# A change to a kernel

A Trainium2 kernel in raw Bass. Each change is traced through the code before it is run; then its result is given, and at the end why.

## The inputs

From the reference program:

~~~python
D_MODEL = 1024
BATCH = 1
SEQ = 1024
DEPTH = 1
DEC_BATCH = 1
DEC_SEQ = 256
PAST_LEN = 128
CHUNK = 128
A_WIDTH = 1024
A_GROUPS = 8
A_GROUP_DIM = A_WIDTH // A_GROUPS
N_HEADS = 8
QK_NOPE_DIM = 128
QK_ROPE_DIM = 64
QK_HEAD_DIM = QK_NOPE_DIM + QK_ROPE_DIM
V_HEAD_DIM = 128
Q_LORA_RANK = 256
KV_LORA_RANK = 128
ROPE_THETA = 10000.0
Q_BLOCK = 128
N_EXPERTS = 16
EXPERT_FF = 1024
CAPACITY_FACTOR = 2
NORM_EPS = 1e-6
OFF_UV = 0
OFF_CQ = OFF_UV + 2 * A_WIDTH
OFF_CKV = OFF_CQ + Q_LORA_RANK
OFF_KR = OFF_CKV + KV_LORA_RANK
OFF_GA = OFF_KR + QK_ROPE_DIM
OFF_GB = OFF_GA + D_MODEL
IN_COLS = OFF_GB + D_MODEL
kernel_name = "hybrid_gmlp_mla_ec_encoder"
_drawn_inputs = setup_inputs
def setup_inputs(seed: int = 0) -> dict:
    key = jax.random.key(seed)
    ks = jax.random.split(key, 24)
    def nrm(k, shape, fan_in):
        return jax.random.normal(k, shape, jnp.float32) * (fan_in ** -0.5)
    def gain(k, shape):
        return 1.0 + 0.02 * jax.random.normal(k, shape, jnp.float32)
    L = DEPTH
    return {
        "x_prompt": jax.random.normal(ks[0], (BATCH, SEQ, D_MODEL), jnp.float32),
        "x_sample": jax.random.normal(ks[1], (DEC_BATCH, DEC_SEQ, D_MODEL), jnp.float32),
        "norm1_g": gain(ks[2], (L, D_MODEL)),
        "w_in": nrm(ks[3], (L, D_MODEL, IN_COLS), D_MODEL),
        "v_norm_g": gain(ks[4], (L, A_WIDTH)),
        "w_spatial": nrm(ks[5], (L, A_GROUPS, CHUNK, CHUNK), CHUNK),
        "b_spatial": gain(ks[6], (L, A_GROUPS, CHUNK)),
        "w_a_out": nrm(ks[7], (L, A_WIDTH, D_MODEL), A_WIDTH),
        "q_norm_g": gain(ks[8], (L, Q_LORA_RANK)),
        "w_uq": nrm(ks[9], (L, Q_LORA_RANK, N_HEADS * QK_HEAD_DIM), Q_LORA_RANK),
        "kv_norm_g": gain(ks[10], (L, KV_LORA_RANK)),
        "w_ukv": nrm(ks[11], (L, KV_LORA_RANK, N_HEADS * (QK_NOPE_DIM + V_HEAD_DIM)), KV_LORA_RANK),
        "q_head_g": gain(ks[12], (L, QK_HEAD_DIM)),
        "k_head_g": gain(ks[13], (L, QK_HEAD_DIM)),
        "w_b_out": nrm(ks[14], (L, N_HEADS * V_HEAD_DIM, D_MODEL), N_HEADS * V_HEAD_DIM),
        "w_out": nrm(ks[15], (L, D_MODEL, D_MODEL), D_MODEL),
        "norm2_g": gain(ks[16], (L, D_MODEL)),
        "w_router": nrm(ks[17], (L, D_MODEL, N_EXPERTS), D_MODEL),
        "w_gate": nrm(ks[18], (L, N_EXPERTS, D_MODEL, EXPERT_FF), D_MODEL),
        "w_up": nrm(ks[19], (L, N_EXPERTS, D_MODEL, EXPERT_FF), D_MODEL),
        "w_down": nrm(ks[20], (L, N_EXPERTS, EXPERT_FF, D_MODEL), EXPERT_FF),
    }
def setup_inputs(seed=0):
    import zlib
    import numpy as np
    out = dict(_drawn_inputs(seed))
    spreads = {}
    factors = {'norm1_g': 2.998,
     'v_norm_g': 5.293,
     'b_spatial': 5.695,
     'q_norm_g': 8.0,
     'kv_norm_g': 8.0,
     'q_head_g': 8.0,
     'k_head_g': 8.0,
     'norm2_g': 3.229}
    for name, (base, spread) in spreads.items():
        noise = np.random.default_rng([zlib.crc32(name.encode()), seed]).standard_normal(out[name].shape)
        drawn = base * np.exp(spread * noise) if base else spread * noise
        out[name] = __import__('jax').numpy.asarray(drawn.astype(out[name].dtype))
    for name, factor in factors.items():
        out[name] = (out[name] * factor).astype(out[name].dtype)
    return out
~~~

## The kernel

This version passes the check below. Parts that the changes do not touch are left out, as marked.

~~~python
from contextlib import ExitStack
import concourse.bass as bass
from concourse import mybir
F32 = mybir.dt.float32
F32R = mybir.dt.float32r
U32 = mybir.dt.uint32
ALU = mybir.AluOpType
ACT = mybir.ActivationFunctionType
AX_X = mybir.AxisListType.X
P = 128
D = 1024
KD = D // P
TP, TS = 1024, 256
T = TP + TS
NCH = T // P
NCH_P = TP // P
BLOCKS = [(0, 512), (512, 512), (1024, 256)]
# ... lines 18 to 21 left out
QR, KVR = 256, 128
OFF_CQ = 2 * D
OFF_KR = OFF_CQ + QR + KVR
OFF_GA = OFF_KR + ROPE
EPS = 1e-6
# ... lines 27 to 34 left out
def build(nc, x_p, x_s, norm1_g, w_in, v_norm_g, w_spatial, b_spatial, w_a_out, q_norm_g, w_uq,
# ... lines 36 to 38 left out
    with ctx:
        def sem(name):
            return ctx.enter_context(nc.semaphore(name))
        def sb(stack, name, shape, dt=F32):
            return stack.enter_context(nc.sbuf_tensor(name, shape, dt))
        def f32(ap):
            return ap.bitcast(F32)
# ... lines 46 to 53 left out
        def bank(b, n=BANK, w=1):
            return PS[:, b * BANK:b * BANK + n * w]
        def lin_set(j, b):
            o = 3 * BANK * j + BLOCKS[b][0]
            return PS[:, o:o + BLOCKS[b][1]]
        def lin_all(j):
            return PS[:, 3 * BANK * j:3 * BANK * j + T]
        ident = sb(ctx, "ident", [P, P])
        ones = sb(ctx, "ones", [P, P])
        small = sb(ctx, "small", [P, 256])
        g1c = small[:, 0:8]
        gqn = small[:, 8:10]
        gkvn = small[:, 10:11]
        gq = small[:, 11:12]
        gqr = small[:, 12:13]
# ... lines 69 to 79 stand in the diff
        rq_s = small[:, 106:116]
        rq_r = small[:, 116:126]
        rq = small[:, 126:136]
        mx = small[:, 136:146]
        nmx = small[:, 146:156]
        psumr = small[:, 156:166]
        prec = small[:, 166:176]
        lmx = small[:, 176:186]
        lsum = small[:, 186:196]
        lrec = small[:, 196:206]
        vg = small[:, 206:207]
        gcol_p = small[:, 207:208]
        gcol_s = small[:, 208:209]
        epsc = small[:, 209:210]
        rk_v = small[:, 210:220]
        rk_s = small[:, 220:230]
        rk_r = small[:, 230:240]
        spare = small[:, 240:241]
        w_raw = sb(ctx, "w_raw", [P, 2, KD, P])
        w_hi = sb(ctx, "w_hi", [P, 2, KD, P], F32R)
        w_lo = sb(ctx, "w_lo", [P, 2, KD, P], F32R)
        stg = sb(ctx, "stg", [P, 2, T])
        gt = sb(ctx, "gt", [P, 2, T])
        region_a = 2 * KD * T * 4
        with ExitStack() as s:
            act_hi = sb(s, "act_hi", [P, KD, T], F32R)
            act_lo = sb(s, "act_lo", [P, KD, T], F32R)
            with ExitStack() as s2:
                x_in = sb(s2, "x_in", [P, NCH, D])
                xn = sb(s2, "xn", [P, 2, D])
                htmp = sb(s2, "htmp", [P, 2, KD, P])
            with ExitStack() as s2:
                tab_q = sb(s2, "tab_q", [P, T])
# ... lines 113 to 191 left out
            raw = sb(s, "raw", [P, 4, 2, D])
            ehi = sb(s, "ehi", [P, 3, 2, D], F32R)
            elo = sb(s, "elo", [P, 3, 2, D], F32R)
        h2, h2T = w_raw[:, :, :, :], gt[:, :, 0:D]
        tab_k, sq_v = gt[:, 0, :], gt[:, 1, :]
        ut = gt[:, 0, :]
# ... lines 198 to 204 stand in the diff
            ld_in0 ld_in1 ld_hi ld_lo gt_in0 gt_in1 o_back o_back_last za_in0 za_in1 z_sum
            aw_in aw_hi aw_lo ap_pe ap_act ap_dve krl_pool
            qk_pe mx_dve nm_dve ex_act rc_dve pr_act pr_dve t_pe th_act tl_dve pv_pe ov_act o_st0 o_st1
            x2_in out_pe x2_dve
            r_in rt_pe0 r_ssq r_std r_rec r_h r_t r_hT r_exp r_dve y_out h_out0 h_out1 a_t a_T tk rt_pe rows_s
            e_in0 e_in1 e_in2 e_in3 e_hi e_lo e_pe g_ap g_as u_ap u_as d_ap d_as
           ix_g ix_s gath tx_pe txs_pe xh_act xl_dve xs_dve silu_p silu_s mul_p mul_s th_pe ths_pe hh_act
            hl_dve hs_dve ob_act ob_dve scat passed_pool passed_pe""".split()
        S = {n: sem(n) for n in names}
        credit = {n: 2 for n in """sp_t sp_y sp_m sp_act sp_tok sp_vn aw_lo aw_hi ap_pe ap_act ap_dve
            qk_pe mx_dve nm_dve ex_act rc_dve pr_act pr_dve t_pe th_act tl_dve pv_pe ov_act ld_lo
            z_sum""".split()}
        credit.update(o_st0=32, o_st1=32, sp_stored=32)
        def at(name, n):
            return n + credit.get(name, 0)
        w_in_s = [S["w_in0"], S["w_in1"]]
        stored = [S["stored0"], S["stored1"]]
        x_in_s = [sem(f"x_loaded{n}") for n in range(5)]
        ld_in = [S["ld_in0"], S["ld_in1"]]
        gt_in = [S["gt_in0"], S["gt_in1"]]
        def mm3(pe, out, lh, ll, rh, rl, first, last):
            pe.matmul(out, lh, rh, start=first, stop=False)
            pe.matmul(out, lh, rl, start=False, stop=False)
            return pe.matmul(out, ll, rh, start=False, stop=last)
        w_in_v = w_in.rearrange("(k p) n -> p k n", p=P)
# ... lines 230 to 275 left out
        def _(sp):
            def load_w(g, j, view):
                sp.wait_ge(S["w_lo_s"], g - 1)
                sp.dma_start(w_raw[:, j], view).then_inc(w_in_s[j], 16)
            col = lambda a: a.rearrange("(p o) -> p o", o=1)
# ... lines 281 to 290 stand in the diff
                             (gk, col(k_head_g)[0:NOPE]), (gkr[0:64], col(k_head_g)[NOPE:HEAD]),
                             (gkr[64:96], col(k_head_g)[NOPE + 32:HEAD]),
                             (gkr[96:128], col(k_head_g)[NOPE:NOPE + 32]), (tab_k, rope_cs)):
                sp.dma_start(dst, src, allow_slow_non_contiguous=True).then_inc(S["params"], 16)
            sp.wait_ge(S["w_lo_s"], 1)
            sp.dma_start(w_raw[:, 0], w_in_v[:, :, OFF_CQ + 2 * P:OFF_CQ + 3 * P]).then_inc(w_in_s[0], 16)
            sp.wait_ge(S["w_lo_s"], 2)
# ... lines 298 to 305 stand in the diff
                        load_w(g0 + 2 * i + j, j, w_tile(kind, 2 * i + j))
            for j in range(2):
                sp.wait_ge(stored[j], 16 * KD)
            sp.wait_ge(S["c_dve"], 21)
            with sp.Fori(0, KD) as i:
# ... lines 311 to 317 left out
                sp.dma_start(bb[:], b_spatial[bass.ds(i, 1), :].to_broadcast([P, P])).then_inc(S["sp_bin"], 16)
# ... lines 319 to 322 left out
            for j in range(2):
                sp.dma_start(stg[:, j, :], y_d[j]).then_inc(ld_in[j], 16)
                load_w(G_A + j, j, w_tile("a", j))
            with sp.Fori(1, KD // 2) as i:
                for j in range(2):
                    sp.wait_ge(S["ld_lo"], at("ld_lo", 2 * i + (j - 1)))
                    sp.dma_start(stg[:, j, :], y_d[2 * i + j]).then_inc(ld_in[j], 16)
            for j in range(2):
                sp.dma_start(gt[:, j, :], g_d[j]).then_inc(gt_in[j], 16)
            with sp.Fori(1, KD // 2) as i:
                for j in range(2):
                    load_w(G_A + 2 * i + j, j, w_tile("a", 2 * i + j))
                    sp.wait_ge(S["evac"], 3 * (G_A - 1) + 3 * (2 * i + j))
                    sp.dma_start(gt[:, j, :], g_d[2 * i + j]).then_inc(gt_in[j], 16)
            uq = w_uq.rearrange("(k p) n -> p k n", p=P)
            sp.wait_ge(S["evac"], 3 * G_A)
            with sp.Fori(0, H) as h:
                sp.wait_ge(S["ap_pe"], at("ap_pe", PE_STEPS * h))
                sp.dma_start(aq_raw[:, :, 0:HEAD], uq[:, :, bass.ds(h * HEAD, HEAD)]).then_inc(S["aw_in"], 16)
                sp.dma_start(aq_raw[:, :, 192:224], uq[:, :, bass.ds(h * HEAD + (NOPE + 32), 32)]).then_inc(S["aw_in"], 16)
                sp.dma_start(aq_raw[:, :, 224:256], uq[:, :, bass.ds(h * HEAD + NOPE, 32)]).then_inc(S["aw_in"], 16)
                sp.dma_start(akv_raw[:], w_ukv[:, bass.ds(h * 256, 256)]).then_inc(S["aw_in"], 16)
# ... lines 345 to 374 left out
            sp.dma_start(g2b[:], norm2_g.rearrange("(o d) -> o d", o=1).to_broadcast([P, D])).then_inc(S["r_in"], 16)
# ... lines 376 to 385 left out
            def load_piece(kind, e, kk, q, slot):
                if not isinstance(q, int) or q >= 4:
# ... lines 388 to 396 left out
        def _(pool):
            def settled():
                pool.sem_inc(S["passed_pool"], 1)
            for n, c in credit.items():
                pool.sem_inc(S[n], c)
            pool.memset(ones[:], 1.0).then_inc(S["consts"], 1)
            pool.memset(ident[:], 1.0).then_inc(S["consts"], 1)
            pool.memset(epsc, EPS).then_inc(S["consts"], 1)
# ... lines 405 to 425 stand in the diff
                        split(g0 + 2 * i + j, j, i + (g0 // 2 + 1 + 2 * j))
            split_loop(G_V)
            split_loop(G_U)
            with pool.Fori(0, KD) as i:
                split(G_GATE + 2 * i, 0, i + (G_GATE // 2 + 1))
                split(G_GATE + 2 * i + 1, 1, i + (G_GATE // 2 + 3))
            split_loop(G_A)
            def head_weights(h):
                pool.wait_ge(S["aw_in"], 64 * h + 64)
                settled()
                pool.tensor_scalar(ak_hi[:], akv_raw[:, 0:P], 1.0, 0.0, ALU.mult, ALU.add).then_inc(S["aw_hi"], 1)
                pool.tensor_scalar(aq_hi[:], aq_raw[:], 1.0, 0.0, ALU.mult, ALU.add).then_inc(S["aw_hi"], 1)
                pool.wait_ge(S["aw_hi"], at("aw_hi", 2 * h + 2))
                pool.tensor_tensor(ak_lo[:], akv_raw[:, 0:P], f32(ak_hi[:]), ALU.subtract).then_inc(S["aw_lo"], 1)
                pool.tensor_tensor(aq_lo[:], aq_raw[:], f32(aq_hi[:]), ALU.subtract).then_inc(S["aw_lo"], 1)
            def head(h, more):
                pool.wait_ge(S["ap_act"], at("ap_act", ACT_STEPS * h + ACT_STEP["kr2_up"]))
                settled()
                pool.tensor_tensor(krl[0:ROPE], rt3, f32(kr2[0:ROPE]), ALU.subtract).then_inc(S["krl_pool"], 1)
# ... lines 445 to 451 left out
            for q in range(QS):
                wh, wl = (w_hi, w_lo) if q % 2 == 0 else (w2_hi, w2_lo)
                if q == 0:
                    pool.wait_ge(S["blk"], 3 * G_OUT)
# ... lines 456 to 459 left out
                for j in range(2):
                    g = G_OUT + 2 * q + j
                    pool.wait_ge(w_in_s[j], 16 * (g // 2 + 1 + 2 * j))
                    settled()
                    pool.tensor_scalar(wh[:, j], w_raw[:, j], 1.0, 0.0, ALU.mult, ALU.add).then_inc(S["w_hi_s"], 1)
                    pool.wait_ge(S["w_hi_s"], g + 1)
                    pool.tensor_tensor(wl[:, j], w_raw[:, j], f32(wh[:, j]), ALU.subtract).then_inc(S["w_lo_s"], 1)
            def gather(e):
# ... lines 468 to 471 left out
                for dst, k, n in ((ixg_p, 0, P), (ixg_s, 2, CAP_S)):
                    pool.tensor_copy(dst[:], rows[0:n, k, bass.ds(e, 1)]).then_inc(S["ix_g"], 1)
                pool.wait_ge(S["ix_g"], 2 * e + 2)
                settled()
                pool.indirect_dma_start(xs_p[:], None, h_d, bass.IndirectOffsetOnAxis(ap=ixg_p[:, 0:1], axis=0)).then_inc(S["gath"], 16)
                pool.indirect_dma_start(xs_s[:], None, h_d, bass.IndirectOffsetOnAxis(ap=ixg_s[:, 0:1], axis=0)).then_inc(S["gath"], 16)
                pool.wait_ge(S["gath"], 32 * e + 32)
            def scatter(e):
                settled()
                for dst, k, n in ((ixs_p, 0, P), (ixs_s, 1, CAP_S)):
                    pool.tensor_copy(dst[:], rows[0:n, k, bass.ds(e, 1)]).then_inc(S["ix_s"], 1)
# ... lines 483 to 486 left out
                pool.indirect_dma_start(y_p, bass.IndirectOffsetOnAxis(ap=ixs_p[:, 0:1], axis=0), ob_p[:], None,
                                        compute_op=ALU.add).then_inc(S["scat"], 16)
                pool.indirect_dma_start(y_s, bass.IndirectOffsetOnAxis(ap=ixs_s[:, 0:1], axis=0), ob_s[:], None,
                                        compute_op=ALU.add).then_inc(S["scat"], 16)
# ... lines 491 to 496 left out
            def frame(e):
                first, last = isinstance(e, int) and e == 0, isinstance(e, int) and e >= E - 1
                if not (first or (isinstance(e, int) and e == 1)):
                    scatter(e - 2)
                if not last:
                    gather(e + 1)
            run_frames(pool, frame)
            scatter(E - 1)
# ... lines 505 to 520 stand in the diff
                                   act_hi[:, k, t0:t0 + tn], act_lo[:, k, t0:t0 + tn], k == 0, k == KD - 1)
                    last.then_inc(S["blk"], 1)
                    if between:
                        between(b)
            def lin_loop(g0, between=None):
# ... lines 526 to 533 stand in the diff
                pe.wait_ge(S[sem_], need)
                for b, (t0, tn) in enumerate(BLOCKS):
                    q = 3 * n + b
                    if q > 1:
                        pe.wait_ge(S["c_stev"], q - 1)
                    pe.matmul(bank(6 + q % 2, tn), ones[:], src[:, t0:t0 + tn], start=True,
# ... lines 540 to 542 left out
            with pe.Fori(0, KD) as i:
                def gating(j, b):
                    t0, tn = BLOCKS[b]
# ... lines 546 to 572 left out
            def lin_split(g0, n0, between=None):
                for j in range(2):
                    pe.wait_ge(S["w_lo_s"], g0 + j + 1)
                    pe.wait_ge(S["evac"], 3 * (g0 + j - 1))
                for k in range(KD):
                    pe.wait_ge(S["ld_lo"], at("ld_lo", n0 + k + 1))
                    for j in range(2):
                        for b, (t0, tn) in enumerate(BLOCKS):
                            last = mm3(pe, lin_set(j, b), w_hi[:, j, k], w_lo[:, j, k],
                                       act_hi[:, k, t0:t0 + tn], act_lo[:, k, t0:t0 + tn], k == 0, k == KD - 1)
                            if k == KD - 1:
                                last.then_inc(S["blk"], 1)
# ... lines 585 to 590 left out
            pe.wait_ge(S["evac"], 3 * G_B)
# ... lines 592 to 707 left out
            pe.wait_ge(S["w_lo_s"], G_OUT + 2)
            pe.wait_ge(S["evac"], 3 * G_OUT)
# ... lines 710 to 715 left out
            for q in range(1, QS - 1):
                pe.wait_ge(S["w_lo_s"], G_OUT + 2 * q + 2)
                for c in range(NCH):
                    out_chunk(q, c)
            pe.wait_ge(S["w_lo_s"], G_OUT + 2 * QS)
# ... lines 721 to 746 left out
            for n, src in enumerate((topv[:, 0], topv[:, 1], topf[:, 0], topf[:, 1])):
                pe.transpose(bank(3)[:, n * E:(n + 1) * E], src, ident[0:E, 0:E]).then_inc(S["rt_pe"], 1)
# ... lines 749 to 776 left out
            def frame(e):
                is0, is1, is_last = (isinstance(e, int) and e == v for v in (0, 1, E))
                for n, (kind, ee, kk, q, slot) in enumerate(pieces(e)):
# ... lines 780 to 807 left out
                    more = not (isinstance(e, int) and e >= E - 1)
# ... lines 809 to 814 left out
            def turn_h(e):
                pe.wait_ge(S["mul_p"], e + 1)
                for k in range(KD):
                    last = pe.transpose(bank(2, D)[:, k * P:(k + 1) * P], hid[:, k * P:(k + 1) * P], ident[:])
                last.then_inc(S["th_pe"], 1)
                pe.wait_ge(S["mul_s"], e + 1)
                pe.wait_ge(S["xs_dve"], e + 2) if not (isinstance(e, int) and e >= E - 1) else None
                for k in range(2):
                    last = pe.transpose(bank(7)[:, k * P:(k + 1) * P], hid_s[:, k * P:(k + 1) * P], ident[:])
                last.then_inc(S["ths_pe"], 1)
# ... lines 825 to 848 stand in the diff
                    if b == 0:
                        if uses is not None:
                            act.wait_ge(stored[j], 16 * uses)
                        if guard is not None:
                            guard()
                    act.activation(stg[:, j, t0:t0 + tn], lin_set(j, b), func).then_inc(S["evac"], 1)
                act.wait_ge(S["evac"], 3 * g + 3)
                act.dma_start(out, stg[:, j, :]).then_inc(stored[j], 16)
            for j in range(2):
                evac(G_V + j, j, ACT.Gelu, v_d[j], None)
            with act.Fori(1, KD // 2) as i:
                for j in range(2):
                    evac(2 * i + (G_V + j), j, ACT.Gelu, v_d[2 * i + j], i,
                         lambda: act.wait_ge(S["v_acc"], 2 * i + (j - 1)))
            rs = [rs_v, krf, rs_v]
            for n in range(3):
                for b, (t0, tn) in enumerate(BLOCKS):
# ... lines 866 to 870 left out
                    act.activation(rs[n][:, t0:t0 + tn], bank(6 + q % 2, tn), ACT.Sqrt, bias=epsc,
                                   scale=1.0 / (QR, KVR, D)[n]).then_inc(S["c_stev"], 1)
            for m in range(2):
                act.wait_ge(S["c_dve"], 9 + m)
                act.activation(cq_hi[:, m], ct[:, m, :], ACT.Copy, scale=gqn[:, m:m + 1]).then_inc(S["c_act"], 1)
            act.wait_ge(S["c_dve"], 13)
            act.activation(ckv_hi[:], ckv[:], ACT.Copy).then_inc(S["c_act"], 1)
# ... lines 878 to 880 left out
            with act.Fori(0, KD) as i:
                def gated(j):
                    g = 2 * i + (G_GATE + j)
                    for b, (t0, tn) in enumerate(BLOCKS):
                        act.wait_ge(S["blk"], 3 * g + (b + 1))
                        if b == 0:
                            act.wait_ge(stored[j], 16 * i + 16 * KD)
                        act.activation(stg[:, j, t0:t0 + tn], lin_set(j, b), ACT.Sigmoid).then_inc(S["evac"], 1)
                        if j == 0:
# ... lines 890 to 892 left out
                            act.activation(vtok[:, t0:t0 + tn], bank(6 + b % 2, tn), ACT.Copy).then_inc(S["sp_tok"], 1)
                            if b == 2:
                                act.activation(wsT[:], bank(6)[:, 2 * P:3 * P], ACT.Copy).then_inc(S["sp_tok"], 1)
                    act.wait_ge(S["evac"], 3 * g + 3)
                    act.dma_start(g_d[2 * i + j], stg[:, j, :]).then_inc(stored[j], 16)
# ... lines 898 to 901 left out
            act.wait_ge(S["blk"], 3 * G_A)
            with act.Fori(0, KD // 2) as i:
                for j in range(2):
                    act.wait_ge(ld_in[j], 16 * i + 16)
                    act.activation(act_hi[:, 2 * i + j, :], stg[:, j, :], ACT.Copy).then_inc(S["ld_hi"], 1)
            with act.Fori(0, KD // 2) as i:
                for j in range(2):
                    act.wait_ge(S["evac"], 6 * i + (3 * G_A + 3 * j + 3))
                    act.dma_start(za_d[2 * i + j], stg[:, j, :]).then_inc(stored[j], 16)
            for j in range(2):
                act.wait_ge(stored[j], 16 * 20)
            with act.Fori(0, H) as h:
# ... lines 914 to 952 left out
                def expo(c):
# ... lines 954 to 956 left out
                    act.activation(prob[:, c % 2, 0:n], bank(s_bank(c), n), ACT.Exp, bias=nmx[:, c:c + 1],
                                   scale=rq[:, c:c + 1], accum_out=psumr[:, c:c + 1]).then_inc(S["ex_act"], 1)
                def norm(c):
                    n = keys(c)
                    act.wait_ge(S["rc_dve"], at("rc_dve", NCH * h + (c + 1)))
                    act.activation(prob[:, c % 2, 0:n], prob[:, c % 2, 0:n], ACT.Copy,
                                   scale=prec[:, c:c + 1]).then_inc(S["pr_act"], 1)
                def high(c):
# ... lines 965 to 969 left out
                    act.activation(pt_hi[:, 0:n, o:o + P], bank(t_bank(c), n * P), ACT.Copy).then_inc(S["th_act"], 1)
                def out(b):
# ... lines 972 to 976 left out
                    act.activation(ostg[:, slot, 0:tn], bank(6 + slot, tn), ACT.Copy).then_inc(S["ov_act"], 1)
# ... lines 978 to 991 left out
            with act.Fori(0, H - 1) as h:
                act.activation(act_hi[:, h, :], o_all[:, h, :], ACT.Copy).then_inc(S["ld_hi"], 1)
            act.wait_ge(S["o_back_last"], 16)
            act.activation(act_hi[:, H - 1, :], o_all[:, H - 1, :], ACT.Copy).then_inc(S["ld_hi"], 1)
            act.wait_ge(S["blk"], 3 * G_OUT)
            with act.Fori(0, KD) as k:
                act.wait_ge(S["z_sum"], at("z_sum", k + 1))
                act.activation(act_hi[:, k, :], z_all[:, k, :], ACT.Copy).then_inc(S["ld_hi"], 1)
            for n in range(NCH + 1):
                if n < NCH:
# ... lines 1002 to 1004 left out
                    act.activation(stg[:, n % 2, 0:D], x2[:, n, :], ACT.Square, accum_out=ssq2[:, n:n + 1]).then_inc(S["r_ssq"], 1)
                    act.wait_ge(S["r_ssq"], n + 1)
                    act.activation(std2[:, n:n + 1], ssq2[:, n:n + 1], ACT.Sqrt, bias=epsc,
                                   scale=1.0 / D).then_inc(S["r_std"], 1)
                if n > 0:
# ... lines 1010 to 1013 left out
                    act.activation(h2T[:, m], bank(2 * m, D), ACT.Copy).then_inc(S["r_hT"], 1)
# ... lines 1015 to 1017 left out
            act.activation(affT[:], PS[0:E, 0:T], ACT.Copy).then_inc(S["a_T"], 1)
            def frame(e):
                is0, is1, is_last = (isinstance(e, int) and e == v for v in (0, 1, E))
                more = not (isinstance(e, int) and e >= E - 1)
                for n, (kind, ee, kk, q, slot) in enumerate(pieces(e)):
# ... lines 1023 to 1030 left out
                    act.activation(ehi[:, pt], raw[:, slot], ACT.Copy).then_inc(S["e_hi"], 1)
# ... lines 1032 to 1045 left out
            def rows_hi(e):
                act.wait_ge(S["tx_pe"], e + 1)
                act.activation(xT_hi[:], bank(0, D), ACT.Copy).then_inc(S["xh_act"], 1)
            def hidden(e):
                act.wait_ge(S["th_pe"], e + 1)
                act.activation(hT_hi[:], bank(2, D), ACT.Copy).then_inc(S["hh_act"], 1)
            def out(e):
                act.wait_ge(S["e_pe"], 12 * E if isinstance(e, int) and e == E - 1 else 12 * e + 20)
                if not (isinstance(e, int) and e == 0):
                    act.wait_ge(S["scat"], 32 * e)
                act.activation(ob_p[:], bank(4, D), ACT.Copy, scale=gates[:, 0, bass.ds(e, 1)]).then_inc(S["ob_act"], 1)
            act.wait_ge(S["y_out"], 32)
            rows_hi(0)
# ... lines 1059 to 1093 stand in the diff
            step(dve.tensor_scalar(tab_k, tab_k, gkr, None, ALU.mult), 1)
            dve.wait_ge(S["evac"], 3 * 2)
            step(dve.tensor_tensor(rs_v[:], ct[:, 0, :], ct[:, 0, :], ALU.mult), 2)
            step(dve.tensor_tensor(acc_v[:], ct[:, 1, :], ct[:, 1, :], ALU.mult), 3)
            step(dve.tensor_tensor(rs_v[:], rs_v[:], acc_v[:], ALU.add), 4)
            dve.wait_ge(S["evac"], 3 * 3)
            step(dve.tensor_tensor(krf[:], ckv[:], ckv[:], ALU.mult), 5)
            dve.wait_ge(S["evac"], 3 * 4)
            step(dve.tensor_tensor(sq_kr[0:ROPE], ct[0:ROPE, 2, :], ct[0:ROPE, 2, :], ALU.mult), 6)
            step(dve.memset(acc_v[:], 0.0), 7)
            with dve.Fori(0, KD // 2) as i:
                for j in range(2):
                    dve.wait_ge(S["evac"], 6 * i + (3 * (G_V + j) + 3))
                    dve.tensor_tensor(sq_v, stg[:, j, :], stg[:, j, :], ALU.mult).then_inc(S["v_sq"], 1)
                    dve.wait_ge(S["v_sq"], 2 * i + (j + 1))
                    dve.tensor_tensor(acc_v[:], acc_v[:], sq_v, ALU.add).then_inc(S["v_acc"], 1)
                    dve.wait_ge(S["v_acc"], 2 * i + (j + 1))
            dve.wait_ge(S["c_stev"], 3)
            step(dve.reciprocal(rs_v[:], rs_v[:]), 8)
# ... lines 1113 to 1115 left out
            step(dve.reciprocal(krf[:], krf[:]), 11)
            step(dve.tensor_tensor(ckv[:], ckv[:], krf[:], ALU.mult), 12)
            step(dve.tensor_scalar(ckv[:], ckv[:], gkvn, None, ALU.mult), 13)
            step(dve.tensor_tensor(krf[0:ROPE], ct[0:ROPE, 2, :], tab_k[0:ROPE], ALU.mult), 14)
            step(dve.tensor_tensor(ct[0:ROPE, 2, :], ct[ROPE:P, 2, :], tab_k[ROPE:P], ALU.mult), 15)
            step(dve.tensor_tensor(krf[0:ROPE], krf[0:ROPE], ct[0:ROPE, 2, :], ALU.add), 16)
            for m in range(2):
                dve.wait_ge(S["c_act"], m + 1)
                step(dve.scalar_tensor_tensor(out=cq_lo[:, m], in0=ct[:, m, :], scalar=gqn[:, m:m + 1],
# ... lines 1125 to 1131 stand in the diff
            with dve.Fori(0, KD) as i:
                dve.wait_ge(S["sp_vin"], 16 * i + 16)
                dve.tensor_tensor(vt[:], vt[:], rs_v[:], ALU.mult).then_inc(S["sp_vn"], 1)
                dve.wait_ge(S["sp_bin"], 32 * i + 32)
                dve.wait_ge(S["sp_uin"], 16 * i + 16)
                dve.wait_ge(S["sp_stored"], at("sp_stored", 16 * i))
                for b, (t0, tn) in enumerate(BLOCKS):
                    dve.wait_ge(S["sp_m"], at("sp_m", 3 * i + (b + 1)))
                    dve.scalar_tensor_tensor(
                        out=yt[:, t0:t0 + tn].rearrange("p (c q) -> p c q", q=P),
                        in0=bank(7 - b % 2, tn).rearrange("p (c q) -> p c q", q=P), scalar=vg,
                        in1=bb[:].unsqueeze(1).to_broadcast([P, tn // P, P]), op0=ALU.mult,
                        op1=ALU.add).then_inc(S["sp_act"], 1)
# ... lines 1145 to 1147 left out
            with dve.Fori(0, KD // 2) as i:
                for j in range(2):
                    dve.wait_ge(S["ld_hi"], 2 * i + (j + 1))
                    dve.tensor_tensor(act_lo[:, 2 * i + j, :], stg[:, j, :], f32(act_hi[:, 2 * i + j, :]),
                                      ALU.subtract).then_inc(S["ld_lo"], 1)
            dve.wait_ge(S["ld_lo"], at("ld_lo", KD))
            def split_lo(n0, src):
                with dve.Fori(0, KD) as k:
                    dve.wait_ge(S["ld_hi"], k + (n0 + 1))
                    dve.tensor_tensor(act_lo[:, k, :], src[:, k, :], f32(act_hi[:, k, :]),
                                      ALU.subtract).then_inc(S["ld_lo"], 1)
            def gate_a(i, j, g, uses):
# ... lines 1160 to 1162 left out
                for b, (t0, tn) in enumerate(BLOCKS):
                    dve.wait_ge(S["blk"], 3 * g + (b + 1))
                    dve.tensor_tensor(stg[:, j, t0:t0 + tn], lin_set(j, b), gt[:, j, t0:t0 + tn],
                                      ALU.mult).then_inc(S["evac"], 1)
# ... lines 1167 to 1169 left out
            dve.wait_ge(S["blk"], 3 * G_B)
            dve.memset(f32(krl[ROPE:P]), 0.0).then_inc(S["c_dve"], 1)
            with dve.Fori(0, H) as h:
# ... lines 1173 to 1227 left out
                def inverse(c):
                    dve.wait_ge(S["ex_act"], at("ex_act", NCH * h + (c + 1)))
                    dve.reciprocal(prec[:, c:c + 1], psumr[:, c:c + 1]).then_inc(S["rc_dve"], 1)
# ... lines 1231 to 1235 left out
                def low(c):
# ... lines 1237 to 1239 left out
                    dve.tensor_tensor(pt_lo[:, 0:n, o:o + P], bank(t_bank(c), n * P).rearrange("p (k q) -> p k q", q=P),
                                      f32(pt_hi[:, 0:n, o:o + P]), ALU.subtract).then_inc(S["tl_dve"], 1)
# ... lines 1242 to 1251 left out
            def gate_b(i, j, g):
                dve.wait_ge(gt_in[j], 16 * i + (16 * KD // 2 + 16))
                for b, (t0, tn) in enumerate(BLOCKS):
                    dve.wait_ge(S["blk"], 3 * g + (b + 1))
                    dve.tensor_tensor(gt[:, j, t0:t0 + tn], lin_set(j, b), gt[:, j, t0:t0 + tn],
                                      ALU.mult).then_inc(S["evac"], 1)
                dve.wait_ge(S["evac"], 3 * g + 3)
                z = z_all[:, 2 * i + j, :]
                dve.tensor_tensor(z, z, gt[:, j, :], ALU.add).then_inc(S["z_sum"], 1)
# ... lines 1261 to 1269 left out
            def residual(q, c, acc):
                dve.wait_ge(S["out_pe"], q * NCH + (c + 1))
                x = x2[:, c, bass.ds(q * QN, QN)]
                dve.tensor_tensor(x, bank(acc)[:, 0:QN], x, ALU.add).then_inc(S["x2_dve"], 1)
# ... lines 1274 to 1279 left out
            dve.wait_ge(S["w_lo_s"], G_OUT + 2 * QS)
            for n in range(NCH):
                residual(QS - 1, n, 4 + n % 2)
                dve.wait_ge(S["r_std"], n + 1)
                dve.reciprocal(rstd2[:, n:n + 1], std2[:, n:n + 1]).then_inc(S["r_rec"], 1)
# ... lines 1285 to 1324 left out
            dve.tensor_scalar(rows[:, 2], bank(3)[:, 3 * E:4 * E], float(TP), None, ALU.add).then_inc(S["rows_s"], 1)
            dve.wait_ge(S["rows_s"], 5)
            dve.wait_ge(S["y_out"], 32)
            def frame(e):
                is0, is1, is_last = (isinstance(e, int) and e == v for v in (0, 1, E))
                more = not (isinstance(e, int) and e >= E - 1)
                for n, (kind, ee, kk, q, slot) in enumerate(pieces(e)):
# ... lines 1332 to 1337 left out
                    dve.tensor_tensor(elo[:, pt], raw[:, slot], f32(ehi[:, pt]), ALU.subtract).then_inc(S["e_lo"], 1)
# ... lines 1339 to 1348 left out
            def gated(e):
                dve.wait_ge(S["e_pe"], 8 if isinstance(e, int) and e == 0 else 12 * e + 4)
# ... lines 1351 to 1406 left out
~~~

## The check

Each version is built for the chip and then run in the instruction-level simulator with its race detector on. The run must end, and the outputs must be finite and agree with the reference within bounds. A version can fail by a data race, a semaphore race, a deadlock, NaN or inf, wrong values, a read of memory that it has not written, or a refusal by the build. The simulator fills memory that was never written with NaN and refuses most reads of bytes that still belong to an earlier tile.

## Change 1, to the kernel above

~~~diff
--- before.py
+++ after.py
@@ -69,11 +69,9 @@
         gk = small[:, 13:14]
         gkr = small[:, 14:15]
         ssq1 = small[:, 16:26]
-        var1 = small[:, 26:36]
         rstd1 = small[:, 36:46]
         std1 = small[:, 46:56]
         ssq2 = small[:, 56:66]
-        var2 = small[:, 66:76]
         rstd2 = small[:, 76:86]
         std2 = small[:, 86:96]
         rq_v = small[:, 96:106]
@@ -198,7 +196,7 @@
         sq_q, sq_qr, sq_k = stg[:, 0, :], gt[:, 0, :], gt[:, 1, :]
         rt1, rt2 = stg[0:ROPE, 1, :], prob[:, :, :].rearrange("p a n -> p (a n)")[0:ROPE, 0:T]
         rt3 = diag[0:ROPE, :]
-        names = """consts params n1_ssq n1_small n1_xn n1_tr n1_h n1_hi n1_lo
+        names = """consts params g1_in tab_in n1_ssq n1_std n1_rec n1_xn n1_tr n1_h n1_hi n1_lo_even n1_lo_odd
             w_in0 w_in1 w_hi_s w_lo_s blk evac stored0 stored1 v_sq v_acc
             c_dve c_act c_sta c_stev
             sp_vin sp_wsin sp_uin sp_bin sp_vn sp_t sp_tok sp_m sp_act sp_y sp_stored
@@ -281,10 +279,13 @@
             for n in range(5):
                 src = x_view[0][:, 2 * n:2 * n + 2] if n < 4 else x_view[1][:, 0:2]
                 sp.dma_start(x_in[:, 2 * n:2 * n + 2], src).then_inc(x_in_s[n], 16)
-            sp.dma_start(w_raw[:, 0], w_in_v[:, :, OFF_CQ:OFF_CQ + P]).then_inc(w_in_s[0], 16)
-            sp.dma_start(w_raw[:, 1], w_in_v[:, :, OFF_CQ + P:OFF_CQ + 2 * P]).then_inc(w_in_s[1], 16)
-            for dst, src in ((g1c, norm1_g.rearrange("(k p) -> p k", p=P)),
-                             (gqn, q_norm_g.rearrange("(k p) -> p k", p=P)), (gkvn, col(kv_norm_g)),
+                if n == 0:
+                    sp.dma_start(g1c, norm1_g.rearrange("(k p) -> p k", p=P),
+                                 allow_slow_non_contiguous=True).then_inc(S["g1_in"], 16)
+                if n in (1, 2):
+                    j = n - 1
+                    sp.dma_start(w_raw[:, j], w_in_v[:, :, OFF_CQ + j * P:OFF_CQ + (j + 1) * P]).then_inc(w_in_s[j], 16)
+            for dst, src in ((gqn, q_norm_g.rearrange("(k p) -> p k", p=P)), (gkvn, col(kv_norm_g)),
                              (gq, col(q_head_g)[0:NOPE]), (gqr[0:64], col(q_head_g)[NOPE:HEAD]),
                              (gqr[64:96], col(q_head_g)[NOPE + 32:HEAD]),
                              (gqr[96:128], col(q_head_g)[NOPE:NOPE + 32]),
@@ -298,8 +299,9 @@
             for a, b, c in ((0, 64, 0), (64, 96, 32), (96, 128, 0)):
                 sp.dma_start(w_raw[:, 1, :, a:b], w_in_v[:, :, OFF_KR + c:OFF_KR + c + b - a])\
                     .then_inc(w_in_s[1], 16)
-            sp.wait_ge(S["n1_lo"], NCH)
-            sp.dma_start(tab_q[:], rope_cs).then_inc(S["params"], 16)
+            sp.wait_ge(S["n1_lo_even"], NCH // 2)
+            sp.wait_ge(S["n1_lo_odd"], NCH // 2)
+            sp.dma_start(tab_q[:], rope_cs).then_inc(S["tab_in"], 16)
             for kind, g0 in (("v", G_V), ("u", G_U)):
                 with sp.Fori(0, KD // 2) as i:
                     for j in range(2):
@@ -405,21 +407,22 @@
             pool.wait_ge(S["consts"], 3)
             pool.affine_select(out=ident[:], in_=ident[:], compare_op=ALU.is_equal, fill=0.0, base=0,
                                pattern=[[-1, P]], channel_multiplier=1).then_inc(S["consts"], 1)
-            with pool.Fori(0, NCH // 2) as i:
-                for j in range(2):
-                    pool.wait_ge(S["n1_hi"], 2 * i + (j + 1))
-                    pool.tensor_tensor(act_lo[:, :, bass.ds((2 * i + j) * P, P)], htmp[:, j],
-                                       f32(act_hi[:, :, bass.ds((2 * i + j) * P, P)]),
-                                       ALU.subtract).then_inc(S["n1_lo"], 1)
             def split(g, j, loads):
                 pool.wait_ge(w_in_s[j], 16 * loads)
-                pool.wait_ge(S["blk"], 3 * (g - 1)) if not isinstance(g, int) or g > 1 else None
+                if not isinstance(g, int) or g > 1:
+                    pool.wait_ge(S["blk"], {2: 5, 3: 6}.get(g, 0) if isinstance(g, int) and g < 4 else 3 * (g - 1))
                 settled()
                 pool.tensor_scalar(w_hi[:, j], w_raw[:, j], 1.0, 0.0, ALU.mult, ALU.add).then_inc(S["w_hi_s"], 1)
                 pool.wait_ge(S["w_hi_s"], g + 1)
                 pool.tensor_tensor(w_lo[:, j], w_raw[:, j], f32(w_hi[:, j]), ALU.subtract).then_inc(S["w_lo_s"], 1)
-            for g in range(4):
-                split(g, g % 2, [1, 1, 2, 4][g])
+            for n in range(0, NCH, 2):
+                pool.wait_ge(S["n1_hi"], n + 1)
+                pool.tensor_tensor(act_lo[:, :, n * P:(n + 1) * P], htmp[:, 0], f32(act_hi[:, :, n * P:(n + 1) * P]),
+                                   ALU.subtract).then_inc(S["n1_lo_even"], 1)
+                if n in (2, 4):
+                    split(n // 2 - 1, n // 2 - 1, 1)
+            split(2, 0, 2)
+            split(3, 1, 4)
             def split_loop(g0):
                 with pool.Fori(0, KD // 2) as i:
                     for j in range(2):
@@ -505,16 +508,9 @@
         @block.tensor
         def _(pe):
             pe.wait_ge(S["consts"], 4)
-            with pe.Fori(0, NCH // 2) as i:
-                for j in range(2):
-                    pe.wait_ge(S["n1_xn"], 2 * i + (j + 1))
-                    for k in range(KD):
-                        last = pe.transpose(bank(2 * j, D)[:, k * P:(k + 1) * P], xn[:, j, k * P:(k + 1) * P], ident[:])
-                    last.then_inc(S["n1_tr"], 1)
             def lin(g, j, between=None):
                 pe.wait_ge(S["w_lo_s"], g + 1)
-                if not isinstance(g, int) or g > 1:
-                    pe.wait_ge(S["evac"], 3 * (g - 1))
+                pe.wait_ge(S["evac"], 5 if isinstance(g, int) and g == 2 else 3 * (g - 1))
                 for b, (t0, tn) in enumerate(BLOCKS):
                     for k in range(KD):
                         last = mm3(pe, lin_set(j, b), w_hi[:, j, k], w_lo[:, j, k],
@@ -526,8 +522,34 @@
                 with pe.Fori(0, KD // 2) as i:
                     for j in range(2):
                         lin(g0 + 2 * i + j, j, (lambda b: between(i, j, b)) if between else None)
-            pe.wait_ge(S["n1_lo"], NCH)
-            for g in range(4):
+            def n1_turn(n):
+                pe.wait_ge(S["n1_xn"], n + 1)
+                if n > 0:
+                    pe.wait_ge(S["n1_h"], n)
+                for k in range(KD):
+                    last = pe.transpose(bank(6, D)[:, k * P:(k + 1) * P], xn[:, n % 2, k * P:(k + 1) * P], ident[:])
+                last.then_inc(S["n1_tr"], 1)
+            def first_tiles(g, b):
+                t0, tn = BLOCKS[b]
+                pe.wait_ge(S["w_lo_s"], g + 1)
+                pe.wait_ge(S["n1_lo_even"], (t0 + tn) // (2 * P))
+                pe.wait_ge(S["n1_lo_odd"], (t0 + tn) // (2 * P))
+                for k in range(KD):
+                    last = mm3(pe, lin_set(g, b), w_hi[:, g, k], w_lo[:, g, k], act_hi[:, k, t0:t0 + tn],
+                               act_lo[:, k, t0:t0 + tn], k == 0, k == KD - 1)
+                last.then_inc(S["blk"], 1)
+            for n in range(6):
+                n1_turn(n)
+            first_tiles(0, 0)
+            n1_turn(6)
+            n1_turn(7)
+            first_tiles(1, 0)
+            n1_turn(8)
+            n1_turn(9)
+            for b in (1, 2):
+                first_tiles(0, b)
+                first_tiles(1, b)
+            for g in (2, 3):
                 lin(g, g % 2)
             lin_loop(G_V)
             for n, (src, need, sem_) in enumerate(((rs_v, 4, "c_dve"), (krf, 5, "c_dve"), (acc_v, KD, "v_acc"))):
@@ -825,24 +847,30 @@
             run_frames(pe, frame)
         @block.scalar
         def _(act):
-            for n in range(NCH):
-                if n % 2 == 0:
-                    act.wait_ge(x_in_s[n // 2], 16)
-                if n > 1:
-                    act.wait_ge(S["n1_ssq"], n - 1)
-                act.activation(xn[:, n % 2], x_in[:, n], ACT.Square, accum_out=ssq1[:, n:n + 1]).then_inc(S["n1_ssq"], 1)
-            act.wait_ge(S["n1_small"], 1)
-            act.activation(std1, var1, ACT.Sqrt).then_inc(S["n1_small"], 1)
-            with act.Fori(0, NCH // 2) as i:
-                for j in range(2):
-                    act.wait_ge(S["n1_h"], 2 * i + (j + 1))
-                    act.activation(act_hi[:, :, bass.ds((2 * i + j) * P, P)], htmp[:, j], ACT.Copy).then_inc(S["n1_hi"], 1)
+            for n in range(NCH + 1):
+                if n < NCH:
+                    if n % 2 == 0:
+                        act.wait_ge(x_in_s[n // 2], 16)
+                    if n > 1:
+                        act.wait_ge(S["n1_ssq"], n - 1)
+                    act.activation(stg[:, n % 2, 0:D], x_in[:, n], ACT.Square, accum_out=ssq1[:, n:n + 1]).then_inc(S["n1_ssq"], 1)
+                    act.wait_ge(S["n1_ssq"], n + 1)
+                    if n == 0:
+                        act.wait_ge(S["consts"], 3)
+                    act.activation(std1[:, n:n + 1], ssq1[:, n:n + 1], ACT.Sqrt, bias=epsc,
+                                   scale=1.0 / D).then_inc(S["n1_std"], 1)
+                if n > 0:
+                    act.wait_ge(S["n1_h"], n)
+                    act.activation(act_hi[:, :, (n - 1) * P:n * P], htmp[:, (n - 1) % 2], ACT.Copy).then_inc(S["n1_hi"], 1)
             dst = [ct[:, 0, :], ct[:, 1, :], ckv[:], ct[:, 2, :]]
-            act.wait_ge(S["n1_lo"], NCH)
-            for g in range(4):
-                for b, (t0, tn) in enumerate(BLOCKS):
-                    act.wait_ge(S["blk"], 3 * g + b + 1)
-                    act.activation(dst[g][:, t0:t0 + tn], lin_set(g % 2, b), ACT.Copy).then_inc(S["evac"], 1)
+            order = [(g, b) for b in range(3) for g in range(2)] + [(g, b) for g in (2, 3) for b in range(3)]
+            for n, (g, b) in enumerate(order):
+                t0, tn = BLOCKS[b]
+                act.wait_ge(S["blk"], n + 1)
+                if g == 2 and b == 0:
+                    act.wait_ge(S["n1_lo_even"], NCH // 2)
+                    act.wait_ge(S["n1_lo_odd"], NCH // 2)
+                act.activation(dst[g][:, t0:t0 + tn], lin_set(g % 2, b), ACT.Copy).then_inc(S["evac"], 1)
             def evac(g, j, func, out, uses, guard=None):
                 for b, (t0, tn) in enumerate(BLOCKS):
                     act.wait_ge(S["blk"], 3 * g + (b + 1))
@@ -1059,35 +1087,29 @@
             run_frames(act, frame)
         @block.vector
         def _(dve):
-            dve.wait_ge(S["n1_ssq"], NCH)
-            dve.tensor_scalar(var1, ssq1, 1.0 / D, EPS, ALU.mult, ALU.add).then_inc(S["n1_small"], 1)
-            dve.wait_ge(S["n1_small"], 2)
-            dve.reciprocal(rstd1, std1).then_inc(S["n1_small"], 1)
-            dve.wait_ge(S["n1_small"], 3)
-            dve.wait_ge(S["params"], 16 * 12)
-            def scaled(n, j, free):
-                if free is not None:
-                    dve.wait_ge(S["n1_tr"], free)
-                dve.tensor_scalar(xn[:, j], x_in[:, n, :], rstd1[:, n:n + 1] if isinstance(n, int) else rstd1[:, bass.ds(n, 1)],
-                                  None, ALU.mult).then_inc(S["n1_xn"], 1)
-            def gained(n, j):
-                dve.wait_ge(S["n1_tr"], n + 1)
-                if not isinstance(n, int) or n > 1:
-                    dve.wait_ge(S["n1_lo"], n - 1)
-                dve.tensor_tensor(htmp[:, j], bank(2 * j, D).rearrange("p (k t) -> p k t", k=KD),
-                                  g1c.unsqueeze(2).to_broadcast([P, KD, P]), ALU.mult).then_inc(S["n1_h"], 1)
-            scaled(0, 0, None)
-            scaled(1, 1, None)
-            gained(0, 0)
-            scaled(2, 0, 1)
-            gained(1, 1)
-            scaled(3, 1, 2)
-            with dve.Fori(1, NCH // 2 - 1) as i:
-                for j in range(2):
-                    gained(2 * i + j, j)
-                    scaled(2 * i + (j + 2), j, 2 * i + (j + 1))
-            gained(NCH - 2, 0)
-            gained(NCH - 1, 1)
+            for n in range(NCH + 2):
+                if n < NCH:
+                    dve.wait_ge(S["n1_std"], n + 1)
+                    dve.reciprocal(rstd1[:, n:n + 1], std1[:, n:n + 1]).then_inc(S["n1_rec"], 1)
+                    dve.wait_ge(S["n1_rec"], n + 1)
+                    if n > 1:
+                        dve.wait_ge(S["n1_tr"], n - 1)
+                    dve.tensor_scalar(xn[:, n % 2], x_in[:, n, :], rstd1[:, n:n + 1], None, ALU.mult).then_inc(S["n1_xn"], 1)
+                if n >= 2 and n % 2:
+                    m = n - 2
+                    dve.wait_ge(S["n1_hi"], m + 1)
+                    dve.tensor_tensor(act_lo[:, :, m * P:(m + 1) * P], htmp[:, 1], f32(act_hi[:, :, m * P:(m + 1) * P]),
+                                      ALU.subtract).then_inc(S["n1_lo_odd"], 1)
+                if 1 <= n <= NCH:
+                    m = n - 1
+                    dve.wait_ge(S["n1_tr"], m + 1)
+                    if m == 0:
+                        dve.wait_ge(S["g1_in"], 16)
+                    if m > 1:
+                        dve.wait_ge(S["n1_lo_odd" if m % 2 else "n1_lo_even"], m // 2)
+                    dve.tensor_tensor(htmp[:, m % 2], bank(6, D).rearrange("p (k t) -> p k t", k=KD),
+                                      g1c.unsqueeze(2).to_broadcast([P, KD, P]), ALU.mult).then_inc(S["n1_h"], 1)
+            dve.wait_ge(S["params"], 16 * 11)
             def step(i_, n):
                 i_.then_inc(S["c_dve"], 1)
                 dve.wait_ge(S["c_dve"], n)
@@ -1125,7 +1147,7 @@
                                               in1=f32(cq_hi[:, m]), op0=ALU.mult, op1=ALU.subtract), 17 + m)
             dve.wait_ge(S["c_act"], 3)
             step(dve.tensor_tensor(ckv_lo[:], ckv[:], f32(ckv_hi[:]), ALU.subtract), 19)
-            dve.wait_ge(S["params"], 16 * 13)
+            dve.wait_ge(S["tab_in"], 16)
             dve.wait_ge(S["c_stev"], 9)
             step(dve.tensor_scalar(tab_q[:], tab_q[:], gqr, None, ALU.mult), 20)
             step(dve.reciprocal(rs_v[:], rs_v[:]), 21)
~~~

### Trace

1. The hunks, in order.
 - `small`: `var1`, `var2` dropped.
 - names: `n1_small`, `n1_lo` out; `g1_in tab_in n1_std n1_rec n1_lo_even n1_lo_odd` in.
 - SP loads: `g1c` goes on its own semaphore; the `w_raw` loads for g=0,1 move between the `x_in` loads.
 - SP: the `tab_q` load waits on the two new lo counts and signals `tab_in`.
 - Pool: act_lo for even chunks only, with split(0) and split(1) interleaved; split(2) and split(3) wait `blk` 5 and 6.
 - PE: transposes use banks 6-7 (`bank(6, D)`); first tiles of g=0,1 run block by block; `lin(2)` waits `evac` 5.
 - Activation: Square goes to `stg`, Sqrt is per chunk with `epsc`, evacuation follows `order`.
 - Vector: per-chunk reciprocal, xn, odd act_lo and htmp; `params` 16*11; later `tab_in` 16.

2. Removed columns. `std2` comes straight from `ssq2` with scale and bias, and no printed line reads `var1` or `var2`. The printed text also shows no remaining `n1_lo` or `n1_small`.

3. Parameter counts. The old list holds g1c, gqn, gkvn, gq, three gqr pieces, gk, three gkr pieces and tab_k: 12, which agrees with `16 * 12`. Without g1c there are 11, and the new wait is `16 * 11`, the full total, so no partial DMA count is relied on. `tab_in` and `g1_in` each have one DMA and a wait of 16. The Trainium skill's DMA page says that only the full 16 means landed, and both waits honour it. An omitted line could wait for `params` 13, but none is printed.

4. Weight loads. `w_in_s[0]` gets 16 from g0 and 16 from g2, the latter issued only after `w_lo_s` 1. `w_in_s[1]` gets 16 from g1, then three DMAs after `w_lo_s` 2, total 64. `split(3, 1, 4)` waits 64. The refill of `w_raw[:, 0]` follows both pool reads of it, because the lo op comes after the `w_hi_s` wait. The `settled()` calls still number four.

5. Activation front loop, n=0. It waits `x_in_s[0]`, Squares into `stg[:, 0, 0:D]`, waits `n1_ssq` 1 and `consts` 3, then writes `std1[:, 0:1]`. Could `consts` 3 arrive before `epsc` is written? Only three memsets increment it until pool itself passes `pool.wait_ge(S["consts"], 3)`, so 3 means all three. At n=2 the reuse of stg slot 0 follows an `n1_ssq` wait. sqrt(ssq/D+eps) then reciprocal equals the former value. `stg` has no other printed user this early, and its next write, evac(G_V), is on the same engine after all those waits.

6. Vector loop. n=0: `n1_std` 1, reciprocal, `n1_rec` 1, xn slot 0. n=1: xn slot 1; m=0 waits `n1_tr` 1 and `g1_in` 16, then htmp slot 0. n=2: xn slot 0 waits `n1_tr` 1; m=1 goes to htmp slot 1. n=3: `n1_tr` 2; odd lo of chunk 1 after `n1_hi` 2; m=2 waits even ≥ 1, i.e. chunk 0's lo, which itself followed its hi. n=4: m=3 waits odd ≥ 1, issued at n=3. n=10: m=9 waits odd ≥ 4 (chunk 7, issued at n=9). n=11: chunk 9's lo, odd = 5. Even is incremented by pool for 0,2,4,6,8, total 5. Each lo semaphore has one producer, so different increments cannot satisfy the same wait.

7. Transpose banks. Is the single pair 6-7 rewritten while Vector reads it? `n1_turn(n)` waits `n1_h` n, the completion of the read of chunk n-1. lin_set(0) is banks 0-2 and lin_set(1) banks 3-5, so first tiles do not meet the htmp reads. `bank(6, D)` covers columns 3072 to 4096, within eight banks. The later statistic matmuls reuse bank 6 after PE has waited odd ≥ 5, which follows `n1_hi` 10 and so `n1_h` 10.

8. Is there a cycle? PE after turn 5 stands at `first_tiles(0, 0)`, needing `w_lo_s` 1, even 2, odd 2. Pool: chunk 0, chunk 2 (`n1_hi` 3), split(0) needing only `w_in0`. Vector gives odd 2 at n=5, needing `n1_hi` 4 and `n1_tr` 4. All precede turn 6. At Vector n=7, m=6 needs `n1_tr` 7 (turn 6) and even 3, which pool gives before split(1). `first_tiles(1, 0)` needs `w_lo_s` 2: split(1) needs only `w_in1`. Turns 8 and 9 need xn 9, 10 and `n1_h` 8, 9. m=8 needs even 4, pool's n=6 on `n1_hi` 7. Then `first_tiles(0, 1)` needs 4 and 4, and block 2 needs 5 and 5; Vector's n=11 needs `n1_hi` 10, from Activation's n=10 on `n1_h` 10. Pool's `blk` 5 wait comes after all its lo work. The chain ends everywhere.

9. Tile data. Block 0 reads chunks 0-3: even 2 covers 0,2 and odd 2 covers 1,3, with their hi parts. 1024/256=4 covers 0-7; 1280/256=5 covers all. PE never reads columns still being written.

10. `blk` order: (0,0)=1, (1,0)=2, (0,1)=3, (1,1)=4, (0,2)=5, (1,2)=6. `order` in Activation matches. Weight slot 0 is free at 5 and slot 1 at 6, matching `{2: 5, 3: 6}`. `lin(2)` reuses banks 0-2 after `evac` 5, which is exactly (0,2). `lin(3)` waits 6. For G_V = 4, `3 * (g - 1)` = 9 means g=2 evacuated. Vector's waits at `evac` 6, 9, 12 still mean ct0 and ct1, ckv, ct2.

11. Region overlay. x_in occupies 40960 bytes, xn 8192, htmp the next 8192 (49152 to 57344 in the stack). `tab_q` (5120 bytes) lies over x_in; its load follows both lo totals, hence every x_in read. Evacuation into `ct` formerly waited `n1_lo` NCH. Now the first four evacuations, into ct[:, 0] and ct[:, 1], can run before the last lo reads of htmp. x_in and xn are already dead: Activation has passed `n1_h` 10, which follows xn 9 and `n1_tr` 10. So only an overlap of ct[:, 0:2] with htmp could race.

12. Where `ct` stands is in omitted lines. From evacuation 5 on, `blk` 5 already implies both lo totals, so the explicit guard at g == 2 adds no ordering. If ct lies within the first 49152 bytes of the stack through its second slice, nothing races. If ct[:, 1] reached past 49152, blocks 0 and 1 of g=1 could race with chunk 8 or 9's lo. The printed lines do not decide this. `rs_v`, `acc_v` and `krf` are written after `evac` 6 and are safe wherever they lie.

13. Operands. Pool touches only SBUF; Vector's htmp multiply has one PSUM input; per-partition scalars and the fp32 bias are ordinary. No new legality issue appears.

14. Weighing. Counts, banks, reuse and progress all close. The riskiest access is the early write of ct[:, 0:2] against the last htmp reads, closed for x_in and xn by `act.wait_ge(S["n1_h"], n)` at n=10 and open for htmp only through an unseen layout. The forecast is a pass, with a data race as the leading alternative.

Verdict before the run: it passes the check (chance of passing: 77 in 100).

### Result

The version passed the check.

## Why change 1 passed

A near version failed with a semaphore race:

~~~text
SemaphoreRace: SP (I-79) increments semaphore 101:params from 176 to 192 and is not ordered after DVE (I-7020)'s wait for it >= 176, which can be met by SP (I-60) (incremented it to 16), SP (I-61) (incremented it to 32), SP (I-62) (incremented it to 48), SP (I-63) (incremented it to 64), SP (I-64) (incremented it to 80), SP (I-65) (incremented it to 96), SP (I-66) (incremented it to 112), SP (I-67) (incremented it to 128), SP (I-68) (incremented it to 144), SP (I-69) (incremented it to 160), SP (I-70) (incremented it to 176) and also by SP (I-61) (incremented it to 32), SP (I-62) (incremented it to 48), SP (I-63) (incremented it to 64), SP (I-64) (incremented it to 80), SP (I-65) (incremente [cut]
~~~

From that version to this one:

~~~diff
--- before.py
+++ after.py
@@ -197,5 +197,5 @@
         rt1, rt2 = stg[0:ROPE, 1, :], prob[:, :, :].rearrange("p a n -> p (a n)")[0:ROPE, 0:T]
         rt3 = diag[0:ROPE, :]
-        names = """consts params g1_in n1_ssq n1_std n1_rec n1_xn n1_tr n1_h n1_hi n1_lo_even n1_lo_odd
+        names = """consts params g1_in tab_in n1_ssq n1_std n1_rec n1_xn n1_tr n1_h n1_hi n1_lo_even n1_lo_odd
             w_in0 w_in1 w_hi_s w_lo_s blk evac stored0 stored1 v_sq v_acc
             c_dve c_act c_sta c_stev
@@ -302,5 +302,5 @@
             sp.wait_ge(S["n1_lo_even"], NCH // 2)
             sp.wait_ge(S["n1_lo_odd"], NCH // 2)
-            sp.dma_start(tab_q[:], rope_cs).then_inc(S["params"], 16)
+            sp.dma_start(tab_q[:], rope_cs).then_inc(S["tab_in"], 16)
             for kind, g0 in (("v", G_V), ("u", G_U)):
                 with sp.Fori(0, KD // 2) as i:
@@ -1148,5 +1148,5 @@
             dve.wait_ge(S["c_act"], 3)
             step(dve.tensor_tensor(ckv_lo[:], ckv[:], f32(ckv_hi[:]), ALU.subtract), 19)
-            dve.wait_ge(S["params"], 16 * 12)
+            dve.wait_ge(S["tab_in"], 16)
             dve.wait_ge(S["c_stev"], 9)
             step(dve.tensor_scalar(tab_q[:], tab_q[:], gqr, None, ALU.mult), 20)
~~~

The easiest place to break was the ordering of the `tab_q` load against the Vector engine's `dve.wait_ge(S["params"], 16 * 11)`.

In the starting kernel Vector waited for `params` 16 * 12 before any scaling. The load waited for `n1_lo` at `NCH`, which depended on that scaling, so the thirteenth increment came after the wait.

The change moves the `params` wait behind the whole norm loop. SP's load now needs only five even and five odd lo counts, and Vector's last odd count is signalled before its `params` wait. Nothing then orders the load's increment after that wait.

The near version still put the load on `params`. Eleven loads reach 176, and the load raises it to 192. The message names that pair: SP (I-79), from 176 to 192, is "not ordered after DVE (I-7020)'s wait for it >= 176".

Here `then_inc(S["tab_in"], 16)` leaves `params` with exactly eleven increments, all required by the wait. `dve.wait_ge(S["tab_in"], 16)` has a single producer. The message faults a later increment that is not ordered after a wait that other increments can meet; for DMA increments like these, it must be ordered after that wait, or after the increments that the wait counted. The Trainium skill's DMA page gives a related hardware reason: a count shared by DMAs in flight can be filled by the later one's early completions. The near version on a chip: not run.

The trace in hindsight. The forecast was right. Step 3 decided it on the semaphores: it recounted twelve old parameter loads, eleven without `g1c`, and saw that 16 * 11 is now the full total and that `tab_in` has one DMA. It did not say that the `tab_q` increment had lost its order after the moved `params` wait, so the reason for the separate semaphore stayed unstated. Steps 11 and 12 rested on the left-out placement of `ct`. The pass settles, for the simulator, that the first four evacuations do not race with the last reads of `htmp`, and that no left-out wait for a higher `params` count hangs this run.

To carry over. When a wait on a shared DMA semaphore is moved later, check that every further increment of it is still ordered after that wait or after the increments that the wait counted, or has its own semaphore as `tab_in` does here.
